# A change to a kernel

A Trainium2 kernel in Tile. Each change is traced through the code before it is run; then its result is given, and at the end why.

## The inputs

From the reference program:

~~~python
D_MODEL = 2048
BATCH = 1
SEQ = 256
DEPTH = 1
CHUNK = 64
Q_BLOCK = 128
D_PLE = 256
EPS = 1e-6
POOL_WIDTH = D_MODEL // 2
POOL_WINDOWS = (2, 4, 8, 16)
POOL_GROUPS = len(POOL_WINDOWS)
POOL_GROUP_WIDTH = POOL_WIDTH // POOL_GROUPS
V_HEAD = 128
MLA_HEADS = (D_MODEL // 2) // V_HEAD
MLA_WIDTH = MLA_HEADS * V_HEAD
QK_NOPE = 128
QK_ROPE = 64
QK_HEAD = QK_NOPE + QK_ROPE
Q_LORA = 512
KV_LORA = 512
ROPE_THETA = 10000.0
MIX_WIDTH = POOL_WIDTH + MLA_WIDTH
IN_COLS = POOL_WIDTH + Q_LORA + KV_LORA + QK_ROPE
PEER_HEADS = 8
PEER_NKEYS = 128
PEER_EXPERTS = PEER_NKEYS * PEER_NKEYS
PEER_DKEY = 256
PEER_HALF = PEER_DKEY // 2
PEER_TOPK = 16
PEER_TOK_BLOCK = 128
N_ATT_HEADS = 8
HEAD_DIM = 128
ATT_WIDTH = N_ATT_HEADS * HEAD_DIM
MOBA_BLOCK = 256
MOBA_TOPK = 3
Q_CHUNK = 128
N_SGU_GROUPS = 8
SGU_GROUP_DIM = 128
SGU_WIDTH = N_SGU_GROUPS * SGU_GROUP_DIM
SGU_CHUNK = 128
IN_WIDTH = 4 * ATT_WIDTH + 3 * SGU_WIDTH + 2 * D_MODEL
NEG_INF = -1e30
def setup_inputs(seed=0):
    out = dict(first_inputs(seed))
    for name, value in second_inputs(seed + 1).items():
        if name != "x":
            out[name + "_2"] = value
    return out
def setup_inputs(seed=0):
    import zlib
    import numpy as np
    out = dict(_drawn_inputs(seed))
    spreads = {}
    factors = {'mix_norm_gain': 3.028,
     'q_lat_gain': 8.0,
     'kv_lat_gain': 6.671,
     'q_norm_gain': 8.0,
     'k_norm_gain': 7.377,
     'ple_norm_gain': 193.078,
     'norm_g_2': 8.0,
     'q_norm_g_2': 34.932,
     'k_norm_g_2': 90.876,
     'sgu_norm_g_2': 24.292,
     'b_spatial_2': 9.861,
     'ffn_norm_gain': 4.114}
    for name, (base, spread) in spreads.items():
        noise = np.random.default_rng([zlib.crc32(name.encode()), seed]).standard_normal(out[name].shape)
        drawn = base * np.exp(spread * noise) if base else spread * noise
        out[name] = __import__('jax').numpy.asarray(drawn.astype(out[name].dtype))
    for name, factor in factors.items():
        out[name] = (out[name] * factor).astype(out[name].dtype)
    return out
~~~

## The kernel

This version passes the check below. Parts that the changes do not touch are left out, as marked.

~~~python
import math
from contextlib import ExitStack
import numpy as np
import concourse.bass as bass
import concourse.tile as tile
from concourse import mybir
from concourse._compat import with_exitstack
from concourse.masks import make_identity
F32 = mybir.dt.float32
F32R = mybir.dt.float32r
BF16 = mybir.dt.bfloat16
I32 = mybir.dt.int32
U32 = mybir.dt.uint32
AF = mybir.ActivationFunctionType
OP = mybir.AluOpType
AX = mybir.AxisListType.X
EPS = 1e-6
GC1 = math.sqrt(2.0 / math.pi)
GC3 = GC1 * 0.044715
NEG = -3.0e38
FH = 64
class Background:
    def __init__(self):
        self.gens, self.credit = [], 0.0
    def add(self, g):
        self.gens.append(g)
    def one(self):
        if not self.gens:
            return 0.0
        try:
            c = next(self.gens[0])
            return 1.0 if c is None else c
        except StopIteration:
            self.gens.pop(0)
            return 0.0
    def run(self, budget):
        self.credit = min(self.credit, 0.0) + budget
        while self.credit > 0 and self.gens:
            self.credit -= self.one()
    def drain(self):
        while self.gens:
            self.one()
        self.credit = 0.0
class Stream:
    def __init__(self):
        self.steps, self.ip, self.im = [], 0, 0
    def prep(self):
        while self.ip < len(self.steps) and self.ip <= self.im + self.steps[self.ip].la:
            self.steps[self.ip].prep()
            self.ip += 1
    def adv(self, n, bg=None, budget=1.0):
        for _ in range(n):
            self.prep()
            self.steps[self.im].mm()
            self.im += 1
            if bg is not None:
                bg.run(budget)
def pipelined(stages, n, cost):
    for i in range(n + len(stages) - 1):
        for s in reversed(range(len(stages))):
            if 0 <= i - s < n:
                stages[s](i - s)
        yield cost
@with_exitstack
def tile_kernel(ctx: ExitStack, tc: tile.TileContext, A, out, dbg=None):
    nc = tc.nc
    V, S, T, G, SP = nc.vector, nc.scalar, nc.tensor, nc.gpsimd, nc.sync
    PS = bass.MemoryType.PSUM
    dbg = dbg or {}
    const = ctx.enter_context(tc.tile_pool(name="const", bufs=1))
    wp = ctx.enter_context(tc.tile_pool(name="wp", bufs=1))
    xp = ctx.enter_context(tc.tile_pool(name="xp", bufs=1))
    psp = ctx.enter_context(tc.tile_pool(name="psp", bufs=4, space=PS))
    ctx.enter_context(tc.manual_schedule())
    def raw_tile():
        return wp.tile([128, 2048], F32, tag="raw", name="raw", bufs=3)
    def wh_tile():
        return wp.tile([128, 512], F32R, tag="wh", name="wh", bufs=8)
    def wl_tile():
        return wp.tile([128, 512], F32R, tag="wl", name="wl", bufs=8)
    def bank(tag):
        return psp.tile([128, 512], F32, tag=tag, name=tag)
    def dump(name, ap):
        if name in dbg:
            SP.dma_start(dbg[name], ap)
    def split(hi, lo, src):
        S.activation(hi, src, AF.Copy)
        V.tensor_tensor(lo, src, hi.bitcast(F32), op=OP.subtract)
    def split_scaled(hi, lo, src, col):
        S.activation(hi, src, AF.Copy, scale=col)
        V.scalar_tensor_tensor(lo, src, col, hi.bitcast(F32), op0=OP.mult, op1=OP.subtract)
    def rsqrt(y, m, n):
        ti = const.tile([128, 16], I32, tag="rs_i", name="rs_i", bufs=2)
        b = const.tile([128, 16], F32, tag="rs_b", name="rs_b", bufs=2)
        ti, b = ti[:, :n], b[:, :n]
        V.tensor_scalar(ti, m.bitcast(I32), 1, None, op0=OP.logical_shift_right)
        V.tensor_scalar(y.bitcast(I32), ti, -1.0, 1597463007.0, op0=OP.mult, op1=OP.add)
        for _ in range(3):
            V.scalar_tensor_tensor(b, y, -0.5, m, op0=OP.mult, op1=OP.mult)
            V.tensor_tensor(b, b, y, op=OP.mult)
            V.scalar_tensor_tensor(y, b, 1.5, y, op0=OP.add, op1=OP.mult)
    def rms_r(y, ssq, n, inv):
        m = const.tile([128, 16], F32, tag="rs_m", name="rs_m", bufs=2)[:, :n]
        V.tensor_scalar(m, ssq, inv, EPS, op0=OP.mult, op1=OP.add)
        rsqrt(y, m, n)
    h = const.tile([128, 2, 2048], F32, name="h")
    ident = const.tile([128, 128], F32, name="ident")
    make_identity(nc, ident)
    gc = const.tile([128, 92], F32, name="gc")
    gst = const.tile([16, 128], F32, name="gst")
# ... lines 111 to 114 left out
    pt = bank("ms")
# ... lines 116 to 118 left out
    def gains_gen():
        g2t = const.tile([76, 128], F32, name="gst2")
# ... lines 121 to 137 left out
        for _ in range(6):
            yield 1.5
        pt = bank("ms")
        T.transpose(pt[:, :76], g2t, ident[:76, :76])
        S.activation(gc[:, 16:92], pt[:, :76], AF.Copy)
        yield 0.3
    def gcol(name, k=0):
        return gc[:, cols[name] + k:cols[name] + k + 1]
    def bcast(ap, n):
        return bass.AP(tensor=ap.tensor, offset=ap.offset, ap=[[0, 128], [1, n]])
    junk = const.tile([128, 512], BF16, name="junk")
    strm = Stream()
    bg = Background()
    class GStep:
        def __init__(self, g, k):
            self.g, self.k = g, k
            self.la = 2 if len(g.chunks) < 3 else 1
        def prep(self):
            g, k = self.g, self.k
            if k % g.kper == 0:
                n = min(g.kper, g.nk - k)
                raw = raw_tile()[:, :n * g.ncols].rearrange("p (k c) -> p k c", k=n)
                src = g.W[(g.k0 + k) * 128:(g.k0 + k + n) * 128, g.col0:g.col0 + g.ncols]
                SP.dma_start(raw, src.rearrange("(k p) c -> p k c", p=128))
                g.raw = raw
            raw = g.raw[:, k % g.kper, :]
            self.w = []
            for c0, sz in g.chunks:
                hi, lo = wh_tile()[:, :sz], wl_tile()[:, :sz]
                split(hi, lo, raw[:, c0:c0 + sz])
                self.w.append((hi, lo))
        def mm(self):
            g, k = self.g, self.k
            if k == 0:
                g.acc = [[bank(g.tags[c]) for c in range(len(g.chunks))] for tb in range(2)]
            first, last = k == 0, k == g.nk - 1
            for tb in range(2):
# ... lines 175 to 189 left out
    C1024 = [(0, 512), (512, 512)]
    def gemm(W, nk, col0, chunks, lhs, evac, k0=0, kper=2, tags=("acc", "acc", "ms"), after=None):
        g = Group()
        g.W, g.nk, g.col0, g.chunks, g.lhs, g.evac, g.k0, g.kper, g.tags, g.after = (
            W, nk, col0, chunks, lhs, evac, k0, kper, tags, after)
        g.ncols = sum(s for _, s in chunks)
        for k in range(nk):
            strm.steps.append(GStep(g, k))
    xt = {}
    def new_xt():
        xt["h"] = xp.tile([128, 16, 256], F32R, tag="xh", name="xh")
        xt["l"] = xp.tile([128, 16, 256], F32R, tag="xl", name="xl")
    def lhs_pair(hi, lo):
        return lambda k, tb: (hi()[:, k, tb * 128:(tb + 1) * 128], lo()[:, k, tb * 128:(tb + 1) * 128])
    lhs_x = lhs_pair(lambda: xt["h"], lambda: xt["l"])
    def transposed(src, col, hi, lo, j, n=2):
        pt = bank("ms")
        for kk in range(n):
            for tb in range(2):
                k = n * j + kk
                T.transpose(pt[:, kk * 256 + tb * 128:kk * 256 + (tb + 1) * 128],
                            src[:, tb, k * 128:(k + 1) * 128], ident)
        for kk in range(n):
            k = n * j + kk
            split_scaled(hi[:, k, :], lo[:, k, :], pt[:, kk * 256:(kk + 1) * 256], col(k))
    def xt_gen(gname, j0, j1):
        for j in range(j0, j1):
            transposed(h, lambda k: gcol(gname, k), xt["h"], xt["l"], j)
            yield
    def flat(t):
        return t.rearrange("p a b -> p (a b)")
    def small(name, n):
        return const.tile([128, n], F32, name=name)
    ssp = {n: const.tile([128, 2, 4], F32, name=f"ss_{n}") for n in ("mix", "ffn", "ple", "n2")}
    rr = {n: small(f"r_{n}", 2) for n in ("mix", "ffn", "ple", "n2")}
    def square_part(name, tb, c0):
        S.activation(junk, h[:, tb, c0:c0 + 512], AF.Square, accum_out=ssp[name][:, tb, c0 // 512:c0 // 512 + 1])
    def finish_r(name):
        ss = const.tile([128, 2], F32, tag="ss2", name="ss2", bufs=2)
        V.tensor_reduce(ss, ssp[name], AX, OP.add)
        rms_r(rr[name], ss, 2, 1.0 / 2048)
    p1 = ExitStack()
    mx = p1.enter_context(tc.tile_pool(name="mx", bufs=1))
    def m8(shape, dt=F32, name="m8"):
        return mx.tile(shape, dt, tag="m8", name=name, bufs=7)
    lat = m8([128, 2, 1024], name="lat")
    krope = mx.tile([128, 2, 64], F32, name="krope")
    xpool = m8([128, 2, 1024], name="xpool")
    band = m8([128, 4, 384], name="band")
    r_lat = mx.tile([128, 4], F32, name="r_lat")
    L = {}
    tabs = {n: mx.tile([128, 2, 64], F32, name=n) for n in ("qc", "qs", "kc", "ks")}
    def ev_lat(tb, c0, sz, ps):
        r = rr["mix"][:, tb:tb + 1]
        n = min(sz, 1024 - c0)
        S.activation(lat[:, tb, c0:c0 + n], ps[:, :n], AF.Copy, scale=r)
        if n < sz:
            S.activation(krope[:, tb], ps[:, n:sz], AF.Copy, scale=r)
    def ev_pool(tb, c0, sz, ps):
        S.activation(xpool[:, tb, c0:c0 + sz], ps, AF.Copy, scale=rr["mix"][:, tb:tb + 1])
    def ev_q(i):
        def f(tb, c0, sz, ps):
            S.activation(L["q"][tb].rearrange("p h d -> p (h d)")[:, 768 * i + c0:768 * i + c0 + sz], ps, AF.Copy,
                         scale=r_lat[:, tb:tb + 1])
        return f
    def ev_kv(base):
        def f(tb, c0, sz, ps):
            S.activation(L["kv"][:, tb].rearrange("p h d -> p (h d)")[:, base + c0:base + c0 + sz], ps, AF.Copy,
                         scale=r_lat[:, 2 + tb:3 + tb])
        return f
    def ev_h(base, ss=None):
        def f(tb, c0, sz, ps):
            d = h[:, tb, base + c0:base + c0 + sz]
            V.tensor_tensor(d, ps, d, op=OP.add)
            if ss:
                square_part(ss, tb, base + c0)
        return f
    gemm(A["w_in"][0], 16, 1024, [(0, 384), (384, 352), (736, 352)], lhs_x, ev_lat, kper=1)
    C512 = [(0, 512)]
    def ev_pool_at(base):
        return lambda tb, c0, sz, ps: ev_pool(tb, base + c0, sz, ps)
    gemm(A["w_in"][0], 16, 0, C512, lhs_x, ev_pool_at(0), kper=4)
# ... lines 272 to 289 left out
    def setup_gen():
        rg = mx.tile([128, 2, 64], F32, name="rg")
        G.dma_start(rg[:, 0], bcast(A["q_norm_gain"][0, 128:192], 64))
        G.dma_start(rg[:, 1], bcast(A["k_norm_gain"][0, 128:192], 64))
        posi = mx.tile([128, 2], I32, name="posi")
        G.dma_start(posi, A["positions"][0].rearrange("(b p) -> p b", p=128))
        inv = mx.tile([128, 32], F32, name="inv")
# ... lines 297 to 310 left out
        V.tensor_scalar(ge, dlt, 0.0, None, op0=OP.is_ge)
        V.tensor_scalar(eq, dlt, 0.0, None, op0=OP.is_equal)
# ... lines 313 to 319 left out
        posf = mx.tile([128, 2], F32, name="posf")
        V.tensor_copy(posf, posi)
        ang = mx.tile([128, 2, 32], F32, name="ang")
        for tb in range(2):
            V.tensor_scalar(ang[:, tb], inv, posf[:, tb:tb + 1], None, op0=OP.mult)
        yield 0.5
        MAGIC = 12582912.0
# ... lines 327 to 329 left out
        trig = mx.tile([128, 2, 2, 32], F32, name="trig")
        kk = mx.tile([128, 2, 32], F32, name="kk")
# ... lines 332 to 353 left out
    def mixstat_gen():
        for c in range(4):
            for tb in range(2):
                square_part("mix", tb, c * 512)
                yield 0.5
        finish_r("mix")
        yield 1.5
# ... lines 361 to 370 left out
    ssl = mx.tile([128, 6], F32, name="ssl")
# ... lines 372 to 381 left out
        for tb in range(2):
# ... lines 383 to 388 left out
    for _ in range(16):
# ... lines 390 to 396 left out
    L["kv"] = mx.tile([128, 2, 8, 256], F32, name="kv")
    def pool_gen():
        dT = xp.tile([128, 8, 256], F32, tag="xh", name="dT")
        wpool = L["wpool"]
        yp = xp.tile([128, 2, 8, 256], F32R, tag="xl", name="yp")
# ... lines 402 to 423 left out
    qkr = {n: mx.tile([128, 4, 256], F32, name=n) for n in ("qTr", "kTr")}
    rqk = {n: mx.tile([128, 2, 8], F32, name=n) for n in ("rq", "rk")}
    ssh = mx.tile([128, 2, 8], F32, name="ssh")
    sqp = mx.tile([128, 8, 64], F32, name="sqp")
    def sumsq(src, n):
        for tb in range(2):
            for hd in range(8):
                S.activation(junk[:, :n], src[tb][:, hd, 0:n], AF.Square, accum_out=ssh[:, tb, hd:hd + 1])
            yield 0.5
    def rotate(dst, x, ct, st, tmp):
        n = x.shape[1]
        cb = ct[:, None, :].to_broadcast([128, n, 64])
        sb = st[:, None, :].to_broadcast([128, n, 64])
        V.tensor_tensor(dst, x, cb, op=OP.mult)
        V.tensor_tensor(tmp, x, sb, op=OP.mult)
        V.tensor_tensor(dst[:, :, 0:32], dst[:, :, 0:32], tmp[:, :, 32:64], op=OP.subtract)
        V.tensor_tensor(dst[:, :, 32:64], dst[:, :, 32:64], tmp[:, :, 0:32], op=OP.add)
    def nope_T(dst, src, colname, hd):
        pt = bank("ms")
        for i in range(2):
            for tb in range(2):
                T.transpose(pt[:, i * 256 + tb * 128:i * 256 + (tb + 1) * 128], src[tb][:, hd + i, 0:128], ident)
        S.activation(dst[:, hd:hd + 2, :].rearrange("p a b -> p (a b)"), pt, AF.Copy, scale=gcol(colname))
    def rope_T(dst, rot, j):
        pt = bank("ms")
        for i in range(2):
            for tb in range(2):
                T.transpose(pt[:, i * 256 + tb * 128:i * 256 + (tb + 1) * 128],
                            rot[:, tb, 4 * j + 2 * i:4 * j + 2 * i + 2, :].rearrange("p a b -> p (a b)"), ident)
        V.tensor_copy(dst[:, 2 * j:2 * j + 2, :].rearrange("p a b -> p (a b)"), pt)
# ... lines 454 to 462 left out
        for tb in range(2):
# ... lines 464 to 472 left out
    krot = mx.tile([128, 2, 64], F32, name="krot")
# ... lines 474 to 482 left out
        for tb in range(2):
# ... lines 484 to 486 left out
        for tb in range(2):
# ... lines 488 to 490 left out
        for tb in range(2):
# ... lines 492 to 500 left out
    mask1 = mx.tile([128, 256], F32, name="mask1")
    G.memset(mask1, 0.0)
    G.memset(mask1[0:64, 192:256], -1e30)
    def softmax(pool, s, ps, rcol, mask, n):
        V.scalar_tensor_tensor(s[:, :n], ps, rcol, mask[:, 256 - n:256], op0=OP.mult, op1=OP.add)
        nm = pool.tile([128, 2], F32, tag="nm", name="nm", bufs=6)
        V.tensor_reduce(nm[:, 0:1], s[:, :n], AX, OP.max, negate=True)
        return nm
    def softmax2(s, nm, n):
        S.activation(s[:, :n], s[:, :n], AF.Exp, bias=nm[:, 0:1], accum_out=nm[:, 1:2])
        V.reciprocal(nm[:, 1:2], nm[:, 1:2])
        S.activation(s[:, :n], s[:, :n], AF.Copy, scale=nm[:, 1:2])
    def probs_T(pool, s0, s1):
        pt = bank("ms")
        T.transpose(pt[:, 0:128], s0[:, 0:128], ident)
        T.transpose(pt[:, 128:256], s1[:, 0:128], ident)
        T.transpose(pt[:, 256:384], s1[:, 128:256], ident)
        pT = pool.tile([128, 384], F32, tag="pT", name="pT", bufs=2)
        S.activation(pT, pt[:, 0:384], AF.Copy)
        return pT
    odone = [0]
    def att_gen():
        rq, kv = rqk["rq"], L["kv"]
        sv, nv, pv = {}, {}, {}
        def scores(hd):
            r, i = 64 * (hd % 2), hd // 2
            ps = bank("ms")
            for tb in range(2):
                n = 128 * (tb + 1)
                o = ps[:, tb * 256:tb * 256 + n]
                T.matmul(o, qkn["qTn"][:, hd, tb * 128:(tb + 1) * 128], qkn["kTn"][:, hd, 0:n], start=True, stop=False)
                T.matmul(o, qkr["qTr"][r:r + 64, i, tb * 128:(tb + 1) * 128], qkr["kTr"][r:r + 64, i, 0:n],
                         start=False, stop=True)
            sv[hd] = [mx.tile([128, 256], F32, tag=f"s{tb}", name=f"s{tb}", bufs=3) for tb in range(2)]
            nv[hd] = [softmax(mx, sv[hd][tb], ps[:, tb * 256:tb * 256 + 128 * (tb + 1)], rq[:, tb, hd:hd + 1], mask1,
                              128 * (tb + 1)) for tb in range(2)]
        def exps(hd):
            for tb in range(2):
                softmax2(sv[hd][tb], nv[hd][tb], 128 * (tb + 1))
        def probs(hd):
            pv[hd] = probs_T(mx, *sv[hd])
        def outs(hd):
            po = bank("ms")
            T.matmul(po[:, 0:256], kv[:, 0, hd, 128:256], pv[hd][:, 0:256], start=True, stop=False)
            T.matmul(po[:, 128:256], kv[:, 1, hd, 128:256], pv[hd][:, 256:384], start=False, stop=True)
            split(ot["h"][:, hd, :], ot["l"][:, hd, :], po[:, 0:256])
            odone[0] = hd + 1
# ... lines 548 to 583 left out
    tk = p2.enter_context(tc.tile_pool(name="tk", bufs=1))
    big = p2.enter_context(tc.tile_pool(name="big", bufs=1))
    PT = big.tile([128, FH, 256], F32, name="PT")
    pq2 = [PT[:, FH - 24 + 8 * i:FH - 16 + 8 * i, :].rearrange("p a b -> p (a b)").rearrange("p (b c) -> p b c", b=2)
           for i in range(2)]
    skT = PT[:, FH - 8:FH, :].rearrange("p a b -> p (a b)").rearrange("p (s n) -> p s n", s=16)
    def t1(dt, name):
        return tk.tile([128, 256], dt, tag="t1", name=name, bufs=5)
    def g2(shape, dt=F32, name="g2"):
        return tk.tile(shape, dt, tag="g2", name=name, bufs=5)
    iota = tk.tile([128, 16], F32, name="iota")
    G.iota(iota, pattern=[[1, 16]], base=0, channel_multiplier=0, allow_small_or_imprecise_dtypes=True)
    r_bc = tk.tile([128, 256], F32, name="r_bc")
    iota8 = tk.tile([128, 128, 8], BF16, name="iota8")
    G.iota(iota8, pattern=[[1, 128], [0, 8]], base=0, channel_multiplier=0, allow_small_or_imprecise_dtypes=True)
    eT = tk.tile([128, 2, 256], BF16, name="eT")
    gT = tk.tile([128, 3, 256], BF16, name="gT")
    vsel2 = [tk.tile([128, 8, 16], F32, name=f"vsel{s}") for s in range(2)]
    i122 = [[tk.tile([128, 8, 16], F32, name=f"i{s}{b}") for s in range(2)] for b in range(2)]
    csel2 = [tk.tile([128, 8, 16], U32, name=f"csel{s}") for s in range(2)]
    esel = [tk.tile([128, 128], F32, name=f"e{s}") for s in range(2)]
    gsel = tk.tile([128, 128], F32, name="gsel")
    PP = {}
    def ev_pq(i):
        def f(tb, c0, sz, ps):
            S.activation(pq2[i][:, tb, c0:c0 + sz], ps, AF.Copy, scale=rr["ffn"][:, tb:tb + 1])
        return f
    for i in range(2):
        gemm(A["w_pq"][0], 16, 1024 * i, C1024, lhs_x, ev_pq(i))
    state = {"fdone": 0, "tdone": 0}
    class UStep:
        def __init__(self, half, f):
            self.half, self.f = half, f
            self.la = 0 if half and not f else 1
        def prep(self):
            e = (self.half * FH + self.f) * 128
            raw = raw_tile()[:, 0:2048]
            SP.dma_start(raw, A["expert_u"][0, e:e + 128, :])
            self.u = []
            for q in range(4):
                pt = bank("ms")
                for i in range(4):
                    k = 4 * q + i
                    T.transpose(pt[:, i * 128:(i + 1) * 128], raw[:, k * 128:(k + 1) * 128], ident)
                hi, lo = wh_tile(), wl_tile()
                split(hi, lo, pt)
                self.u.append((hi, lo))
        def mm(self):
            acc = bank("acc")[:, 0:256]
            for k in range(16):
                hi, lo = self.u[k // 4]
# ... lines 635 to 640 left out
            S.activation(a, acc, AF.Square)
            S.activation(a, a, AF.Copy, scale=GC3, bias=GC1)
            V.tensor_tensor(a, a, acc, op=OP.mult)
            pend.append((self.f, acc, a))
    pend = []
    def u_finish():
        if not pend:
            return
        f, x, a = pend.pop()
        S.activation(a, a, AF.Tanh)
        td = state["tdone"]
        if td:
            V.scalar_tensor_tensor(a[:, :td], a[:, :td], 1.0, x[:, :td], op0=OP.add, op1=OP.mult)
            V.tensor_tensor(PT[:, f, :td], a[:, :td], PT[:, f, :td], op=OP.mult)
        if td < 256:
            V.scalar_tensor_tensor(PT[:, f, td:], a[:, td:], 1.0, x[:, td:], op0=OP.add, op1=OP.mult)
        state["fdone"] = f + 1
    class VStep:
        la = 1
        acc = None
        def __init__(self, half, f):
            self.half, self.f = half, f
        def prep(self):
            e = (self.half * FH + self.f) * 128
            raw = raw_tile()[:, 0:2048]
            SP.dma_start(raw, A["expert_v"][0, e:e + 128, :])
            ph = t1(F32R, "ph")
            pl = t1(F32R, "pl")
            split(ph, pl, PT[:, self.f, :])
            self.p = (ph, pl)
            self.w = []
            for c in range(4):
                hi, lo = wh_tile(), wl_tile()
                split(hi, lo, raw[:, c * 512:(c + 1) * 512])
                self.w.append((hi, lo))
        def mm(self):
            first, last = self.f == 0, self.f == FH - 1
            if first:
                VStep.acc = [[bank("acc" if tb == 0 else "ms") for c in range(4)] for tb in range(2)]
# ... lines 680 to 687 left out
            if last:
                for tb in range(2):
                    for c in range(4):
                        d = h[:, tb, c * 512:(c + 1) * 512]
                        V.tensor_tensor(d, VStep.acc[tb][c], d, op=OP.add)
                        if self.half == 1:
                            square_part("ple", tb, c * 512)
    for half in range(2):
        for f in range(FH):
            strm.steps.append(UStep(half, f))
        for f in range(FH):
            strm.steps.append(VStep(half, f))
    def sk_gen():
        sk = raw_tile().rearrange("p (a b) -> p a b", a=16)
        S.dma_start(sk[:, 0:8], A["sub_k1"][0].rearrange("h n d -> n h d"))
        S.dma_start(sk[:, 8:16], A["sub_k2"][0].rearrange("h n d -> n h d"))
        yield
        yield
        yield
        yield
        for j in range(4):
            pt = bank("ms")
            for i in range(4):
                T.transpose(pt[:, i * 128:(i + 1) * 128], sk[:, 4 * j + i, :], ident)
            V.tensor_copy(skT[:, 4 * j:4 * j + 4, :].rearrange("p a b -> p (a b)"), pt)
            yield
        pt = bank("ms")
        for tb in range(2):
            T.transpose(pt[:, tb * 128:(tb + 1) * 128], rr["ffn"][:, tb:tb + 1].to_broadcast([128, 128]), ident)
        V.tensor_copy(r_bc, pt[:, 0:256])
        yield
    def p_gen():
        pin = g2([128, 2, 256], name="pin")
        S.dma_start(pin, A["p"][0, 0].rearrange("(b p) c -> p b c", p=128))
        PP["h"] = g2([128, 2, 256], F32R, "pph")
        PP["l"] = g2([128, 2, 256], F32R, "ppl")
        yield
        yield
        yield
        pt = bank("ms")
        for kk in range(2):
            for tb in range(2):
                T.transpose(pt[:, kk * 256 + tb * 128:kk * 256 + (tb + 1) * 128],
                            pin[:, tb, kk * 128:(kk + 1) * 128], ident)
        split(flat(PP["h"]), flat(PP["l"]), pt)
        yield
    def scores_gen(grp):
        for h2 in range(2):
            qT = []
            for i in range(2):
                hd = 2 * h2 + i
                pt = bank("ms")
                for side in range(2):
                    for tb in range(2):
                        c0 = hd * 256 + side * 128
                        T.transpose(pt[:, side * 256 + tb * 128:side * 256 + (tb + 1) * 128],
                                    pq2[grp][:, tb, c0:c0 + 128], ident)
                t = g2([128, 2, 256], name="qT")
                S.activation(t.rearrange("p a b -> p (a b)"), pt, AF.Copy)
                qT.append(t)
                yield 0.5
            for tb in range(2):
                ps = bank("ms")
                for i in range(2):
                    for side in range(2):
                        T.matmul(ps[:, (2 * i + side) * 128:(2 * i + side + 1) * 128],
                                 qT[i][:, side, tb * 128:(tb + 1) * 128],
                                 skT[:, side * 8 + 4 * grp + 2 * h2 + i, :], start=True, stop=True)
                s = g2([128, 4, 128], name="sc")
                S.activation(s.rearrange("p a b -> p (a b)"), ps, AF.Copy)
                yield 0.5
                yield from topk_pair(tb, 4 * grp + 2 * h2, s)
    def top16(vals, idx, src, n):
        tmp = g2([128, 256], name="mr")[:, :n]
        V.max(vals[:, 0:8], src)
        V.max_index(idx[:, 0:8], vals[:, 0:8], src)
        V.match_replace(tmp, vals[:, 0:8], src, NEG)
        V.max(vals[:, 8:16], tmp)
        V.max_index(idx[:, 8:16], vals[:, 8:16], tmp)
    def topk_pair(tb, h0, s):
        vsel, i12, csel = vsel2[tb], i122[tb], csel2[tb]
        for i in range(2):
            hd = h0 + i
            v12 = tk.tile([128, 2, 16], F32, tag="v12", name="v12", bufs=2)
            ix = tk.tile([128, 2, 16], U32, tag="ix", name="ix", bufs=2)
# ... lines 773 to 781 left out
    def topk_gen(tb):
        vsel, i12, csel = vsel2[tb], i122[tb], csel2[tb]
        ci = csel.rearrange("p a b -> p (a b)")
        rc = tk.tile([128, 128], U32, tag="rc", name="rc", bufs=2)
        rf = tk.tile([128, 8, 16], F32, tag="rf", name="rf", bufs=2)
        for side in range(2):
            if side == 0:
                V.tensor_scalar(rc, ci, 4, None, op0=OP.logical_shift_right)
            else:
                V.tensor_scalar(rc, ci, 15, None, op0=OP.bitwise_and)
            V.tensor_copy(rf.rearrange("p a b -> p (a b)"), rc)
            for h2 in range(4):
                oh = g2([128, 2, 16, 16], name="oh")
                hs = slice(2 * h2, 2 * h2 + 2)
                V.tensor_tensor(oh, rf[:, hs][:, :, :, None].to_broadcast([128, 2, 16, 16]),
                                iota[:, None, None, :].to_broadcast([128, 2, 16, 16]), op=OP.is_equal)
                V.tensor_tensor(oh, oh, i12[side][:, hs][:, :, None, :].to_broadcast([128, 2, 16, 16]), op=OP.mult)
                V.tensor_reduce(esel[side][:, 32 * h2:32 * h2 + 32].rearrange("p (a b) -> p a b", a=2), oh, AX, OP.add)
                yield 1.9
        g3 = gsel.rearrange("p (a b) -> p a b", a=8)
        V.tensor_tensor(g3, vsel, vsel[:, :, 0:1].to_broadcast([128, 8, 16]), op=OP.subtract)
        S.activation(gsel, gsel, AF.Exp)
        sm = tk.tile([128, 8], F32, tag="sm", name="sm", bufs=2)
        V.tensor_reduce(sm, g3, AX, OP.add)
        V.reciprocal(sm, sm)
        V.scalar_tensor_tensor(g3, g3, 0.5, sm[:, :, None].to_broadcast([128, 8, 16]), op0=OP.mult, op1=OP.mult)
        yield
        pt = bank("ms")
        for i, src in enumerate((esel[0], esel[1], gsel)):
            T.transpose(pt[:, i * 128:(i + 1) * 128], src, ident)
        tt = slice(tb * 128, (tb + 1) * 128)
        S.activation(eT[:, :, tt], pt[:, 0:256].rearrange("p (a b) -> p a b", a=2), AF.Copy)
        S.activation(gT[:, 0, tt], pt[:, 256:384], AF.Copy)
        rest = t1(F32, "rest")
        V.tensor_tensor(rest[:, 0:128], pt[:, 256:384], gT[:, 0, tt], op=OP.subtract)
        V.tensor_copy(gT[:, 1, tt], rest[:, 0:128])
        V.tensor_tensor(gT[:, 2, tt], rest[:, 0:128], gT[:, 1, tt], op=OP.subtract)
        dump(f"e1_{tb}", esel[0])
        dump(f"e2_{tb}", esel[1])
        dump(f"g_{tb}", gsel)
        yield
    def gate_gen(half):
        if half:
            V.tensor_scalar(eT[:, 0, :], eT[:, 0, :], -float(FH), None, op0=OP.add)
        def one_hots(b):
            t = slice(8 * b, 8 * b + 8)
            o2 = g2([128, 128, 8], BF16, "o2")
            o1 = tk.tile([128, FH, 8], BF16, tag="o1", name="o1", bufs=1)
            o3 = tk.tile([128, 3, FH, 8], BF16, tag="o3", name="o3", bufs=2)
            V.tensor_tensor(o2, iota8, eT[:, 1:2, t].to_broadcast([128, 128, 8]), op=OP.is_equal)
            V.tensor_tensor(o1, iota8[:, 0:FH], eT[:, 0:1, t].to_broadcast([128, FH, 8]), op=OP.is_equal)
            V.tensor_tensor(o3, o1[:, None].to_broadcast([128, 3, FH, 8]),
                            gT[:, :, None, t].to_broadcast([128, 3, FH, 8]), op=OP.mult)
            return o2, o3
        def products(oh):
            acc = bank("acc")
            o2, o3 = oh
            for j in range(8):
                for i in range(3):
                    T.matmul(acc[:, j * FH:(j + 1) * FH], o2[:, :, j], o3[:, i, :, j], start=(i == 0), stop=(i == 2))
            return acc
        def place(b, acc):
            fd = state["fdone"]
            av = acc.rearrange("p (t f) -> p f t", f=FH)
            tt = slice(8 * b, 8 * b + 8)
            if fd:
                V.tensor_tensor(PT[:, 0:fd, tt], av[:, 0:fd], PT[:, 0:fd, tt], op=OP.mult)
            if fd < FH:
                S.activation(PT[:, fd:FH, tt], av[:, fd:FH], AF.Copy)
            state["tdone"] = 8 * b + 8
        oh = one_hots(0)
        acc = None
        yield
        for b in range(32):
            if acc is not None:
                place(b - 1, acc)
            acc = products(oh)
            if b < 31:
                oh = one_hots(b + 1)
            yield 3.2
        place(31, acc)
        yield
    def xs_gen():
        for k in range(16):
            x = t1(F32, "xs")
            V.tensor_tensor(x, xt["h"][:, k, :].bitcast(F32), xt["l"][:, k, :].bitcast(F32), op=OP.add)
            V.tensor_tensor(x, x, r_bc, op=OP.mult)
            split(xt["h"][:, k, :], xt["l"][:, k, :], x)
            yield 1.0
    for _ in range(3):
        bg.one()
        strm.adv(1)
    bg.add(sk_gen())
    strm.adv(13, bg, 2)
    bg.drain()
    bg.add(scores_gen(0))
    xs = Background()
    xs.add(xs_gen())
    for k in range(16):
        strm.adv(1, bg, 0.7)
        xs.one()
    bg.add(scores_gen(1))
    bg.add(topk_gen(0))
    bg.add(topk_gen(1))
    bg.add(gate_gen(0))
    strm.adv(FH - 1, bg, 3.3)
    bg.drain()
    strm.adv(1)
    u_finish()
    strm.adv(FH)
    state.update(fdone=0, tdone=0)
    bg.add(gate_gen(1))
    bg.add(p_gen())
    strm.adv(FH - 1, bg, 3.3)
    bg.drain()
    strm.adv(1)
    u_finish()
    pp = None
    def ev_pp(tb, c0, sz, ps):
        S.activation(pp[:, tb, c0:c0 + sz], ps, AF.Copy, scale=0.5)
    def ev_gate(base):
        def f(tb, c0, sz, ps):
            t = g2([128, 512], name="gt")
            S.activation(t, ps, AF.Tanh, scale=rhalf[:, tb:tb + 1])
            V.scalar_tensor_tensor(t, t, 1.0, pp[:, tb, c0:c0 + sz], op0=OP.add, op1=OP.mult)
            d = h[:, tb, base + c0:base + c0 + sz]
            V.tensor_tensor(d, d, t, op=OP.add)
            square_part("n2", tb, base + c0)
        return f
    rhalf = small("rhalf", 2)
    lhs_pp = lhs_pair(lambda: PP["h"], lambda: PP["l"])
    for i in range(2):
        gemm(A["w_ple_proj"][0], 2, 1024 * i, C1024, lhs_pp, ev_pp)
        gemm(A["w_ple_gate"][0], 16, 1024 * i, C1024, lhs_x, ev_gate(1024 * i))
    strm.adv(FH)
    dump("h2", h)
    if "stop2" in dbg:
        return
    pp = PT[:, 0:8, :].rearrange("p a b -> p (a b)").rearrange("p (b c) -> p b c", b=2)
    strm.adv(2)
    finish_r("ple")
    V.tensor_scalar(rhalf, rr["ple"], 0.5, None, op0=OP.mult)
    new_xt()
    bg.add(xt_gen("ple", 0, 8))
    bg.one()
    bg.one()
    strm.adv(16, bg)
    bg.drain()
    strm.adv(2)
    x_old = dict(xt)
    xn2 = {}
    strm.adv(16)
    p2.close()
    dump("h3", h)
    new_xt()
    bg.add(xt_gen("n2", 0, 8))
    bg.one()
    bg.one()
    finish_r("n2")
    p3 = ExitStack()
    b8 = p3.enter_context(tc.tile_pool(name="b8", bufs=1))
    r2 = rr["n2"]
    r2h = small("r2h", 2)
    V.tensor_scalar(r2h, r2, 0.5, None, op0=OP.mult)
    def t8(dt=F32):
        return b8.tile([128, 2048], dt, tag="b8", name="b8", bufs=9)
    B = {}
    def nat(n):
        return B[n].rearrange("p (b c) -> p b c", b=2)
    def get(n, tb):
        return B[n].rearrange("p (b h d) -> p b h d", b=2, d=128)[:, tb]
    def ev_plain(n):
        def f(tb, c0, sz, ps):
            if n not in B:
                B[n] = t8()
            S.activation(nat(n)[:, tb, c0:c0 + sz], ps, AF.Copy, scale=r2[:, tb:tb + 1])
        return f
    def ev_tanh(n):
        def f(tb, c0, sz, ps):
            if n not in B:
                B[n] = t8()
            S.activation(nat(n)[:, tb, c0:c0 + sz], ps, AF.Tanh, scale=r2h[:, tb:tb + 1])
        return f
    def gelu_gen(n):
        for tb in range(2):
            for c in range(2):
                x = nat(n)[:, tb, c * 512:(c + 1) * 512]
                a = b8.tile([128, 512], F32, tag="ga2", name="ga2", bufs=3)
                S.activation(a, x, AF.Square)
                V.tensor_scalar(a, a, GC3, GC1, op0=OP.mult, op1=OP.add)
                V.tensor_tensor(a, a, x, op=OP.mult)
                yield
                S.activation(a, a, AF.Tanh)
                V.scalar_tensor_tensor(x, a, 1.0, x, op0=OP.add, op1=OP.mult)
                yield
    def silu_gen(n):
        for tb in range(2):
            for c in range(2):
                x = nat(n)[:, tb, c * 512:(c + 1) * 512]
                a = b8.tile([128, 512], F32, tag="ga2", name="ga2", bufs=3)
                S.activation(a, x, AF.Tanh, scale=0.5)
                V.scalar_tensor_tensor(x, a, 1.0, x, op0=OP.add, op1=OP.mult)
                yield
    ss8 = b8.tile([128, 2, 8], F32, name="ss8")
    rq2 = b8.tile([128, 2, 8], F32, name="rq2")
    rk2 = b8.tile([128, 2, 8], F32, name="rk2")
    rv2 = b8.tile([128, 2, 8], F32, name="rv2")
    def head_ss(n):
        for tb in range(2):
            for c in range(2):
                a = b8.tile([128, 512], F32, tag="ga2", name="ga2", bufs=3)
                S.activation(a, nat(n)[:, tb, c * 512:(c + 1) * 512], AF.Square)
                V.tensor_reduce(ss8[:, tb, 4 * c:4 * c + 4], a.rearrange("p (h d) -> p h d", d=128), AX, OP.add)
    def qstat_gen():
        head_ss("q")
        yield
        rms_r(flat(rq2), flat(ss8), 16, 1.0 / 128)
        V.tensor_scalar(flat(rq2), flat(rq2), 128 ** -0.5, None, op0=OP.mult)
        yield
    def kstat_gen():
        head_ss("k")
        yield
        rms_r(flat(rk2), flat(ss8), 16, 1.0 / 128)
        yield
        for tb in range(2):
            V.tensor_tensor(get("k", tb), get("k", tb), rk2[:, tb][:, :, None].to_broadcast([128, 8, 128]), op=OP.mult)
            yield
    mask2 = b8.tile([128, 256], F32, name="mask2")
# ... lines 1010 to 1012 left out
    sgain = b8.tile([128, 128], F32, name="sgain")
    wsT = b8.tile([128, 8, 128], F32, name="wsT")
    def ws_gen():
        S.dma_start(sgain, bcast(A["sgu_norm_g_2"][0], 128))
        w = b8.tile([128, 8, 128], F32, name="wsn")
        S.dma_start(w, A["w_spatial_2"][0].rearrange("g t s -> t g s"))
        yield
        yield
        yield
        for j in range(2):
            pt = bank("ms")
            for i in range(4):
                T.transpose(pt[:, i * 128:(i + 1) * 128], w[:, 4 * j + i, :], ident)
            d = wsT[:, 4 * j:4 * j + 4, :]
            V.tensor_copy(flat(d), pt)
            G.affine_select(d, d, pattern=[[0, 4], [1, 128]], compare_op=OP.is_ge, fill=0.0, base=0,
                            channel_multiplier=-1)
            yield
    def att2_gen():
        B["att"] = t8()
        for hd in range(8):
# ... lines 1034 to 1037 left out
            qk = b8.tile([128, 2, 256], F32, tag="qk", name="qk", bufs=2)
# ... lines 1039 to 1046 left out
            s = [b8.tile([128, 256], F32, tag=f"s{tb}", name=f"s{tb}", bufs=2) for tb in range(2)]
# ... lines 1048 to 1062 left out
    TT = {}
    def to_T(n, src, scale):
        TT[n + "h"], TT[n + "l"] = t8(F32R), t8(F32R)
        hi, lo = (TT[n + x].rearrange("p (k t) -> p k t", k=8) for x in "hl")
# ... lines 1067 to 1078 left out
    def ya_gen():
        for tb in range(2):
            V.tensor_tensor(nat("att")[:, tb], nat("att")[:, tb], nat("za")[:, tb], op=OP.mult)
            yield
        dump("att", nat("att"))
        yield from to_T("a", "att", 0.5)
    def vnorm_gen():
        head_ss("vb")
        yield
        rms_r(flat(rv2), flat(ss8), 16, 0.25 / 128)
        V.tensor_scalar(flat(rv2), flat(rv2), 0.5, None, op0=OP.mult)
        yield
        for tb in range(2):
            for g in range(8):
                x = get("vb", tb)[:, g, :]
                V.scalar_tensor_tensor(x, x, rv2[:, tb, g:g + 1], sgain, op0=OP.mult, op1=OP.mult)
            yield
    def sgu_gen():
        for tb in range(2):
# ... lines 1098 to 1112 left out
    def on(*gens):
        def f():
            for g in gens:
                bg.add(g())
        return f
    W2 = A["w_in_2"][0]
    for n, i, ev, after in (
        ("q", 0, ev_plain, on(qstat_gen)),
        ("k", 1, ev_plain, on(kstat_gen)),
        ("v", 2, ev_plain, on(att2_gen)),
        ("za", 3, ev_plain, on(lambda: silu_gen("za"))),
        ("vb", 5, ev_plain, on(lambda: gelu_gen("vb"), vnorm_gen, ya_gen)),
# ... lines 1125 to 1132 left out
    def ev_ya(i):
        def f(tb, c0, sz, ps):
            d = nat(f"ga{i}")[:, tb, c0:c0 + sz]
            V.scalar_tensor_tensor(d, d, 1.0, ps, op0=OP.add, op1=OP.mult)
        return f
    def ev_yb(i):
        def f(tb, c0, sz, ps):
            d = nat(f"gb{i}")[:, tb, c0:c0 + sz]
            a = nat(f"ga{i}")[:, tb, c0:c0 + sz]
            V.scalar_tensor_tensor(d, d, 1.0, ps, op0=OP.add, op1=OP.mult)
            V.tensor_tensor(a, a, d, op=OP.add)
        return f
    def pair_T(n):
        return lhs_pair(lambda: TT[n + "h"].rearrange("p (k t) -> p k t", k=8),
                        lambda: TT[n + "l"].rearrange("p (k t) -> p k t", k=8))
    for i in range(2):
        gemm(A["w_proj_a_2"][0], 8, 1024 * i, C1024, pair_T("a"), ev_ya(i))
        gemm(A["w_proj_b_2"][0], 8, 1024 * i, C1024, pair_T("b"), ev_yb(i))
    def ev_out(base):
        def f(tb, c0, sz, ps):
            d = h[:, tb, base + c0:base + c0 + sz]
            V.scalar_tensor_tensor(d, ps, 0.5, d, op0=OP.mult, op1=OP.add)
            SP.dma_start(out[0, tb * 128:(tb + 1) * 128, base + c0:base + c0 + sz], d)
        return f
    for i in range(2):
        gemm(A["w_out_2"][0], 16, 1024 * i, C1024, lhs_x, ev_out(1024 * i))
    strm.adv(8, bg)
    bg.drain()
    bg.add(ws_gen())
    strm.adv(8, bg)
    strm.adv(16 * 10, bg, 1)
    bg.drain()
    if "att" in dbg:
        dump("q2", nat("ga0"))
    mt = {}
    def merged_gen(i, j0, j1):
        for j in range(j0, j1):
            pt = bank("ms")
            for kk in range(2):
                for tb in range(2):
                    k = 2 * j + kk
                    T.transpose(pt[:, kk * 256 + tb * 128:kk * 256 + (tb + 1) * 128],
                                nat(f"ga{i}")[:, tb, k * 128:(k + 1) * 128], ident)
            k0 = 8 * i + 2 * j
            split(flat(xt["h"][:, k0:k0 + 2, :]), flat(xt["l"][:, k0:k0 + 2, :]), pt)
            yield
    strm.adv(16)
    new_xt()
    bg.add(merged_gen(0, 0, 4))
    strm.adv(8, bg)
    bg.drain()
    strm.adv(8)
    bg.add(merged_gen(1, 0, 4))
    bg.run(1)
    strm.adv(8, bg)
    bg.drain()
    strm.adv(24)
    p3.close()
_INS = ['x', 'p', 'positions', 'mix_norm_gain', 'w_in', 'w_pool', 'pool_scale', 'q_lat_gain', 'kv_lat_gain', 'w_uq',
        'w_ukv', 'q_norm_gain', 'k_norm_gain', 'w_out', 'ffn_norm_gain', 'w_pq', 'sub_k1', 'sub_k2', 'expert_u',
        'expert_v', 'ple_norm_gain', 'w_ple_gate', 'w_ple_proj', 'norm_g_2', 'w_in_2', 'q_norm_g_2', 'k_norm_g_2',
        'sgu_norm_g_2', 'w_spatial_2', 'b_spatial_2', 'w_proj_a_2', 'w_proj_b_2', 'w_out_2']
_OUT = (1, 256, 2048)
def kernel(**inputs):
# ... lines 1197 to 1200 left out
    for name in _INS:
        a = np.ascontiguousarray(inputs[name])
        arrays[f"in_{name}_dram"] = a
        aps[name] = nc.dram_tensor(f"in_{name}_dram", a.shape, mybir.dt.from_np(a.dtype), kind="ExternalInput").ap()
    out = nc.dram_tensor("out_0_dram", _OUT, F32, kind="ExternalOutput").ap()
# ... lines 1206 to 1210 left out
~~~

## The check

Each version is built for the chip and then run in the instruction-level simulator with its race detector on. The run must end, and the outputs must be finite and agree with the reference within bounds. A version can fail by a data race, a semaphore race, a deadlock, NaN or inf, wrong values, a read of memory that it has not written, or a refusal by the build. The simulator fills memory that was never written with NaN and refuses most reads of bytes that still belong to an earlier tile. Tile gives a tile its slot at its first write; tiles of one tag take their slots in the order in which the code first writes them, while other ready work may be reordered; a deadlock over slots is found when the kernel is built.

## Change 1, to the kernel above

~~~diff
--- before.py
+++ after.py
@@ -46,6 +46,8 @@
         self.steps, self.ip, self.im = [], 0, 0
     def prep(self):
         while self.ip < len(self.steps) and self.ip <= self.im + self.steps[self.ip].la:
+            if sum(s.nw for s in self.steps[self.im:self.ip + 1]) > 8:
+                break
             self.steps[self.ip].prep()
             self.ip += 1
     def adv(self, n, bg=None, budget=1.0):
@@ -151,7 +153,8 @@
     class GStep:
         def __init__(self, g, k):
             self.g, self.k = g, k
-            self.la = 2 if len(g.chunks) < 3 else 1
+            self.la = 3
+            self.nw = len(g.chunks)
         def prep(self):
             g, k = self.g, self.k
             if k % g.kper == 0:
@@ -606,12 +609,16 @@
     PP = {}
     def ev_pq(i):
         def f(tb, c0, sz, ps):
-            S.activation(pq2[i][:, tb, c0:c0 + sz], ps, AF.Copy, scale=rr["ffn"][:, tb:tb + 1])
+            if i:
+                S.activation(pq2[i][:, tb, c0:c0 + sz], ps, AF.Copy)
+            else:
+                S.activation(pq2[i][:, tb, c0:c0 + sz], ps, AF.Copy, scale=rr["ffn"][:, tb:tb + 1])
         return f
     for i in range(2):
         gemm(A["w_pq"][0], 16, 1024 * i, C1024, lhs_x, ev_pq(i))
-    state = {"fdone": 0, "tdone": 0}
+    state = {"fdone": 0, "tdone": 0, "bank": "ms"}
     class UStep:
+        nw = 4
         def __init__(self, half, f):
             self.half, self.f = half, f
             self.la = 0 if half and not f else 1
@@ -657,6 +664,7 @@
         state["fdone"] = f + 1
     class VStep:
         la = 1
+        nw = 4
         acc = None
         def __init__(self, half, f):
             self.half, self.f = half, f
@@ -701,6 +709,10 @@
         sk = raw_tile().rearrange("p (a b) -> p a b", a=16)
         S.dma_start(sk[:, 0:8], A["sub_k1"][0].rearrange("h n d -> n h d"))
         S.dma_start(sk[:, 8:16], A["sub_k2"][0].rearrange("h n d -> n h d"))
+        pt = bank("ms")
+        for tb in range(2):
+            T.transpose(pt[:, tb * 128:(tb + 1) * 128], rr["ffn"][:, tb:tb + 1].to_broadcast([128, 128]), ident)
+        V.tensor_copy(r_bc, pt[:, 0:256])
         yield
         yield
         yield
@@ -711,11 +723,6 @@
                 T.transpose(pt[:, i * 128:(i + 1) * 128], sk[:, 4 * j + i, :], ident)
             V.tensor_copy(skT[:, 4 * j:4 * j + 4, :].rearrange("p a b -> p (a b)"), pt)
             yield
-        pt = bank("ms")
-        for tb in range(2):
-            T.transpose(pt[:, tb * 128:(tb + 1) * 128], rr["ffn"][:, tb:tb + 1].to_broadcast([128, 128]), ident)
-        V.tensor_copy(r_bc, pt[:, 0:256])
-        yield
     def p_gen():
         pin = g2([128, 2, 256], name="pin")
         S.dma_start(pin, A["p"][0, 0].rearrange("(b p) c -> p b c", p=128))
@@ -736,7 +743,7 @@
             qT = []
             for i in range(2):
                 hd = 2 * h2 + i
-                pt = bank("ms")
+                pt = bank(state["bank"])
                 for side in range(2):
                     for tb in range(2):
                         c0 = hd * 256 + side * 128
@@ -747,7 +754,7 @@
                 qT.append(t)
                 yield 0.5
             for tb in range(2):
-                ps = bank("ms")
+                ps = bank(state["bank"])
                 for i in range(2):
                     for side in range(2):
                         T.matmul(ps[:, (2 * i + side) * 128:(2 * i + side + 1) * 128],
@@ -805,8 +812,8 @@
         V.tensor_reduce(sm, g3, AX, OP.add)
         V.reciprocal(sm, sm)
         V.scalar_tensor_tensor(g3, g3, 0.5, sm[:, :, None].to_broadcast([128, 8, 16]), op0=OP.mult, op1=OP.mult)
-        yield
-        pt = bank("ms")
+        yield 4.0
+        pt = bank(state["bank"])
         for i, src in enumerate((esel[0], esel[1], gsel)):
             T.transpose(pt[:, i * 128:(i + 1) * 128], src, ident)
         tt = slice(tb * 128, (tb + 1) * 128)
@@ -851,14 +858,14 @@
             state["tdone"] = 8 * b + 8
         oh = one_hots(0)
         acc = None
-        yield
+        yield 4.0
         for b in range(32):
             if acc is not None:
                 place(b - 1, acc)
             acc = products(oh)
             if b < 31:
                 oh = one_hots(b + 1)
-            yield 3.2
+            yield 2.6
         place(31, acc)
         yield
     def xs_gen():
@@ -868,18 +875,25 @@
             V.tensor_tensor(x, x, r_bc, op=OP.mult)
             split(xt["h"][:, k, :], xt["l"][:, k, :], x)
             yield 1.0
-    for _ in range(3):
+    strm.adv(2)
+    for _ in range(4):
         bg.one()
         strm.adv(1)
     bg.add(sk_gen())
-    strm.adv(13, bg, 2)
-    bg.drain()
-    bg.add(scores_gen(0))
     xs = Background()
     xs.add(xs_gen())
-    for k in range(16):
-        strm.adv(1, bg, 0.7)
+    for k in range(6, 16):
+        bg.one()
+        if k >= 8:
+            xs.one()
+        strm.adv(1)
+    bg.drain()
+    bg.add(scores_gen(0))
+    for k in range(8):
         xs.one()
+        strm.adv(1, bg, 0.5)
+    strm.adv(8, bg, 1.3)
+    state["bank"] = "acc"
     bg.add(scores_gen(1))
     bg.add(topk_gen(0))
     bg.add(topk_gen(1))
@@ -892,18 +906,20 @@
     state.update(fdone=0, tdone=0)
     bg.add(gate_gen(1))
     bg.add(p_gen())
-    strm.adv(FH - 1, bg, 3.3)
+    strm.adv(FH - 1, bg, 1.6)
     bg.drain()
     strm.adv(1)
     u_finish()
     pp = None
-    def ev_pp(tb, c0, sz, ps):
-        S.activation(pp[:, tb, c0:c0 + sz], ps, AF.Copy, scale=0.5)
+    def ev_pp(base):
+        def f(tb, c0, sz, ps):
+            S.activation(pp[:, tb, base + c0:base + c0 + sz], ps, AF.Copy, scale=0.5)
+        return f
     def ev_gate(base):
         def f(tb, c0, sz, ps):
             t = g2([128, 512], name="gt")
             S.activation(t, ps, AF.Tanh, scale=rhalf[:, tb:tb + 1])
-            V.scalar_tensor_tensor(t, t, 1.0, pp[:, tb, c0:c0 + sz], op0=OP.add, op1=OP.mult)
+            V.scalar_tensor_tensor(t, t, 1.0, pp[:, tb, base + c0:base + c0 + sz], op0=OP.add, op1=OP.mult)
             d = h[:, tb, base + c0:base + c0 + sz]
             V.tensor_tensor(d, d, t, op=OP.add)
             square_part("n2", tb, base + c0)
@@ -911,32 +927,33 @@
     rhalf = small("rhalf", 2)
     lhs_pp = lhs_pair(lambda: PP["h"], lambda: PP["l"])
     for i in range(2):
-        gemm(A["w_ple_proj"][0], 2, 1024 * i, C1024, lhs_pp, ev_pp)
+        gemm(A["w_ple_proj"][0], 2, 1024 * i, C1024, lhs_pp, ev_pp(1024 * i))
+    for i in range(2):
         gemm(A["w_ple_gate"][0], 16, 1024 * i, C1024, lhs_x, ev_gate(1024 * i))
     strm.adv(FH)
     dump("h2", h)
     if "stop2" in dbg:
         return
-    pp = PT[:, 0:8, :].rearrange("p a b -> p (a b)").rearrange("p (b c) -> p b c", b=2)
+    pp = PT[:, 0:16, :].rearrange("p a b -> p (a b)").rearrange("p (b c) -> p b c", b=2)
     strm.adv(2)
     finish_r("ple")
     V.tensor_scalar(rhalf, rr["ple"], 0.5, None, op0=OP.mult)
     new_xt()
     bg.add(xt_gen("ple", 0, 8))
     bg.one()
+    strm.adv(1)
     bg.one()
+    strm.adv(1)
     strm.adv(16, bg)
     bg.drain()
-    strm.adv(2)
-    x_old = dict(xt)
-    xn2 = {}
-    strm.adv(16)
+    bg.add(xt_gen("n2", 0, 8))
+    strm.adv(1)
+    for j in range(4):
+        strm.adv(2)
+        bg.one()
+    strm.adv(7)
     p2.close()
     dump("h3", h)
-    new_xt()
-    bg.add(xt_gen("n2", 0, 8))
-    bg.one()
-    bg.one()
     finish_r("n2")
     p3 = ExitStack()
     b8 = p3.enter_context(tc.tile_pool(name="b8", bufs=1))
@@ -1156,10 +1173,13 @@
         return f
     for i in range(2):
         gemm(A["w_out_2"][0], 16, 1024 * i, C1024, lhs_x, ev_out(1024 * i))
-    strm.adv(8, bg)
+    strm.adv(2)
+    for j in range(4):
+        bg.one()
+        strm.adv(1)
     bg.drain()
     bg.add(ws_gen())
-    strm.adv(8, bg)
+    strm.adv(10, bg)
     strm.adv(16 * 10, bg, 1)
     bg.drain()
     if "att" in dbg:
@@ -1179,12 +1199,13 @@
     strm.adv(16)
     new_xt()
     bg.add(merged_gen(0, 0, 4))
-    strm.adv(8, bg)
+    strm.adv(2)
+    strm.adv(6, bg)
     bg.drain()
     strm.adv(8)
     bg.add(merged_gen(1, 0, 4))
-    bg.run(1)
-    strm.adv(8, bg)
+    strm.adv(2)
+    strm.adv(6, bg)
     bg.drain()
     strm.adv(24)
     p3.close()
~~~

### Trace

1. Hunks in order.
- `Stream.prep`: stops when the sum of `nw` over steps `im..ip` exceeds 8. Tags `wh`, `wl` (8 slots each), `raw` (3).
- `GStep`: `la` becomes 3, `nw` is the chunk count; `UStep` and `VStep` get `nw = 4`.
- `ev_pq(1)`: no scale by `rr["ffn"]`.
- `sk_gen`: `r_bc` is written in its first segment, no longer in its last.
- `scores_gen`, `topk_gen`: bank tag taken from `state["bank"]`, "ms" then "acc".
- Yield costs and budgets altered in `topk_gen`, `gate_gen` and the drivers.
- Driver of `w_pq`: 2+4+10 steps, then 8+8, with `xs_gen` started at k=8 of the first group.
- `pp` covers `PT[:, 0:16]`; both projection groups come before both gate groups.
- `xt_gen("n2")` starts inside the second gate group, with no `new_xt()`.
- The `q` group and the merged groups get different interleavings.

2. Weight slots. Two-chunk group: `im..im+3` is 4·2 = 8 tiles, so `la = 3` is just reached. Three chunks: 3+3 = 6, and a third step would make 9, so one step ahead. U or V: 4+4 = 8. Can the break starve the step about to run? For `ip == im` the sum is at most 4, so it is always prepared. A tile nine places on reuses one belonging to a step below `im`, whose `mm()` is already emitted. At V63: 4+2+2 = 8 with both steps of the first projection. Closed by `> 8`. `g.raw` for `kper` 2 or 4 is set at `k % g.kper == 0`, and steps are prepared in order.

3. Step totals. `w_pq`: 2+4+10 = 16 and 8+8 = 16, as 3+13 and 16 before. After V: `adv(2)` projection 0, two single steps projection 1, `adv(16)` gate 0, then 1+4·2+7 = 16 gate 1. `q`: 2+4+10 = 16. Merged: 2+6 = 8, twice. All counts agree with the reordered `gemm` loops.

4. Is `r_bc` written before `xs_gen` reads it at k=8? `sk_gen` is queued behind whatever `xt_gen` left. The lines that open `p2` and queue that generator are left out. Should four pieces remain (j=4..7), the four `bg.one()` calls produce them, k=6 meets `StopIteration`, k=7 runs `sk_gen` to its first yield and writes `r_bc`, and k=8 reads it. This split also fits `adv(2)` first, and k=8 of the group needing j=4. With eight pieces left, `r_bc` would come too late. The unseen lines decide; printed code shows no contradiction, only a narrow margin. `rr["ffn"]` has no visible later `finish_r`, so it too is made in the left-out part.

5. The `raw` tile of `sk_gen` on the k=7 timetable: DMA at k=7, yields at 8, 9, 10, transposes at 11, 12, 13, 14. Weight raws written meanwhile: (10,11) in step 7, (12,13) in step 9, (14,15) in step 11, and the next group's in step 13. With `sk` holding one of three slots, does (14,15) block? Rows (10,11) are split by step 8, so a slot comes free. Even if it had to wait for `sk`, the last transposes stand before step 14 on the PE queue and need only steps up to 13, whose splits stand earlier. Their four `ms` banks follow the `r_bc` bank, which is evacuated first. No cycle.

6. Scaling in place. `xs` pieces 0..7 run at k=8..15 of the first group: piece 0 overwrites `xt[...][:, 0, :]` after step 0 was emitted, piece 7 after step 7. Pieces 8..15 run before steps 0..7 of the second group. Every second-group step k finds slice k scaled: k=0 by piece 0, k=7 by piece 7, k=8 by piece 8 at loop trip 0, k=15 by piece 15 at trip 7. So `ev_pq(1)` without scale is right, and group 0 reads only unscaled slices. U steps see all sixteen scaled, as before.

7. PSUM tags. While `w_pq` group 1 holds four `acc` banks (2 chunks × 2 token halves), `scores_gen(0)` still uses "ms". The switch stands after `strm.adv(8, bg, 1.3)`, when that group is evacuated. In the U phase an `acc` bank x stays live from `mm()` until `u_finish`. Can several score banks in one `bg.run(3.3)` block on it? Live at once: pending U, the current U, one transient score bank, later one gate product; at most four. Each score bank is drained by the `S.activation` right after its matmuls. A strict rotation would be a concern if four came between two U steps; the cost of `topk_pair` is left out. Slots come from a free pool at first write, so a released transient slot serves the next one. Remaining doubt is small.

8. PT reuse. `pq2` sits in rows 40..55 and `skT` in 56..63; `u_finish` writes row f. Scores must be emitted before f reaches 40. Budget during group 1 is 8·0.5+8·1.3 = 14.4 against 11.2 before, so `scores_gen(1)` ends no later than in the earlier version. `place` follows both top-k generators in the queue.

9. Second half budget: 63·1.6 = 100.8 against 4+32·2.6+1 = 88.2 for the gate and about 4 for `p_gen`; `bg.drain()` covers any rest before U63. `fdone` and `tdone` are read when the instructions are emitted, so either multiplication order stays consistent.

10. `pp`: 16·256 = 4096 = 2·2048 floats. Projection i writes `base + c0` with base 0 or 1024, and `ev_gate` reads the same base. All V splits of `PT` are emitted by `strm.adv(FH)`. `pp` is bound before the first evacuation, and the closure sees the rebinding. `PP` tiles retire before the `gt` tiles of the shared `g2` tag are needed.

11. `xt_gen("n2")` over live `xt`. After `adv(1)`: trip 0 has steps 0..2 emitted and writes slices 0,1; trip 1 has 0..4 and writes 2,3; trip 3 has 0..8 and writes 6,7. No later gate step reads them. Its source `h` columns 0..1023 are final after gate 0; gate 1 touches 1024 and up. j=4..7 come after gate 1, written before `q` steps 2..5, and first read at step 8. Since `ev_plain` applies `r2` at evacuation, `finish_r("n2")` precedes its use. The transposes use "ms", while the gate holds "acc".

12. Merged parts. `merged_gen(0)` gets six budgeted steps for four pieces; slices 0..7 are written before the first output step. `merged_gen(1)` starts after output steps 0,1, finishes within the next six and the drain, and slice 8 is read first in `strm.adv(24)`. Its source `ga1` is complete after group b1. `new_xt()` still precedes the first write.

13. Weighing. No printed line yields a fault. The riskiest new access is the read of `r_bc` at k=8, which depends on the unseen queue state and is closed by the k=7 `bg.one()` if four transposes remain; the second is the `acc` tag shared by scores and pending U results. The forecast is that the version passes.

Verdict before the run: it passes the check (chance of passing: 77 in 100).

### Result

The version passed the check.

## Why change 1 passed

A near version deadlocked:

~~~text
DeadlockException: Deadlock detected!
Tile acc_3383 (needed by I-3384, InstMatmult from kernel.py::745) is waiting for a slot of tag 'acc' (without tag= or offset=, a tile's tag is its name) of pool 'psp' (bufs=4); all of that tag's slots are held by acc_3367, acc_3368, acc_3369, acc_3370.
Tile raw_3581 (needed by I-3582, InstDMACopy from kernel.py::161) is waiting for a slot of tag 'raw' (without tag= or offset=, a tile's tag is its name) of pool 'wp' (bufs=3); all of that tag's slots are held by raw_3395, raw_3461, raw_3529.
If the tiles on a line above must be live at the same time, raise bufs= for their tag or give some of them another tag.
[cut]
~~~

From that version to this one:

~~~diff
--- before.py
+++ after.py
@@ -47,4 +47,6 @@
     def prep(self):
         while self.ip < len(self.steps) and self.ip <= self.im + self.steps[self.ip].la:
+            if sum(s.nw for s in self.steps[self.im:self.ip + 1]) > 8:
+                break
             self.steps[self.ip].prep()
             self.ip += 1
@@ -152,5 +154,6 @@
         def __init__(self, g, k):
             self.g, self.k = g, k
-            self.la = 3 if len(g.chunks) < 3 else 1
+            self.la = 3
+            self.nw = len(g.chunks)
         def prep(self):
             g, k = self.g, self.k
@@ -614,6 +617,7 @@
     for i in range(2):
         gemm(A["w_pq"][0], 16, 1024 * i, C1024, lhs_x, ev_pq(i))
-    state = {"fdone": 0, "tdone": 0}
+    state = {"fdone": 0, "tdone": 0, "bank": "ms"}
     class UStep:
+        nw = 4
         def __init__(self, half, f):
             self.half, self.f = half, f
@@ -661,4 +665,5 @@
     class VStep:
         la = 1
+        nw = 4
         acc = None
         def __init__(self, half, f):
@@ -739,5 +744,5 @@
             for i in range(2):
                 hd = 2 * h2 + i
-                pt = bank("acc")
+                pt = bank(state["bank"])
                 for side in range(2):
                     for tb in range(2):
@@ -750,5 +755,5 @@
                 yield 0.5
             for tb in range(2):
-                ps = bank("acc")
+                ps = bank(state["bank"])
                 for i in range(2):
                     for side in range(2):
@@ -809,5 +814,5 @@
         V.scalar_tensor_tensor(g3, g3, 0.5, sm[:, :, None].to_broadcast([128, 8, 16]), op0=OP.mult, op1=OP.mult)
         yield 4.0
-        pt = bank("acc")
+        pt = bank(state["bank"])
         for i, src in enumerate((esel[0], esel[1], gsel)):
             T.transpose(pt[:, i * 128:(i + 1) * 128], src, ident)
@@ -889,4 +894,5 @@
         strm.adv(1, bg, 0.5)
     strm.adv(8, bg, 1.3)
+    state["bank"] = "acc"
     bg.add(scores_gen(1))
     bg.add(topk_gen(0))
~~~

The easiest break is the `acc` tag, which has four slots (`bufs=4`). While the second `w_pq` group runs, `g.acc` holds all four: two chunks times two token halves, from its step 0 until evacuation after its step 15. `scores_gen(0)` runs between those steps.

The near version took its banks there with `pt = bank("acc")`. Its message shows this: `acc_3383`, needed by I-3384 at the first transpose of `scores_gen`, waits while `acc_3367` to `acc_3370` hold every slot. Those four are consecutive, as one group's accumulators would be. The group's remaining matmuls are written after that transpose for the same engine, so the banks never come free. The wait of `raw_3581` is likely a consequence, since weight preparation stops with the stream.

Here `pt = bank(state["bank"])` and the matching `ps` line start from `"bank": "ms"`. `state["bank"] = "acc"` comes only after `strm.adv(8, bg, 1.3)`, when the group has emitted its evacuation. The rule comes from the code and the message: under `tc.manual_schedule()`, a temporary must not need a slot of a tag when all of that tag's slots are held by tiles that are released only after later work on the same queue.

The near version also lacked the `> 8` test in `prep`. The message does not show whether the bank change alone, without that test, would have passed; that was not run.

On a chip. No chip run of this version is shown, and a pass in the simulator leaves that open.

The trace in hindsight. Step 7 decided it: the second group holds four `acc` banks, `scores_gen(0)` uses "ms", and the switch follows evacuation. The near version's message confirms that reason. Step 2 is false in a small count: "a tile nine places on reuses one" should be eight, as `wh` and `wl` have eight slots; its conclusion stands. The other counts recompute correctly.

Step 4 rested on left-out lines (how many `xt_gen` pieces remain), and steps 7 and 8 partly on the unseen cost of `topk_pair`. The pass settles for this build that `r_bc` was written in time, that the "acc" use in the U phase does not deadlock, and that `pq2` and `skT` were read before `PT` rows overwrote them.

To carry over. When background work is moved to another PSUM tag, count the banks that the foreground group holds across the steps between which that work is emitted, and check that any switch of tag comes after the group's evacuation.
